# A change to a kernel

A Trainium2 kernel in raw Bass. Each change is traced through the code before it is run; then its result is given, and at the end why.

## The inputs

From the reference program:

~~~python
D_MODEL = 1024
BATCH = 1
SEQ = 256
DEPTH = 2
MEM_LEN = 256
ROPE_THETA = 500000.0
ROPE_FRAC = 4
LN_EPS = 1e-5
NEG_INF = -1e30
DEEPNORM_ALPHA = (2 * DEPTH) ** 0.25
DEEPNORM_BETA = (8 * DEPTH) ** -0.25
A_HEADS = 4
A_QK_DIM = D_MODEL // 32
A_V_DIM = 2 * A_QK_DIM
A_QBLK = 128
B_HEADS = 6
B_HEAD_DIM = D_MODEL // 16
B_GROUPS = ((128, 1), (512, 4), (2048, 16))
C_HEADS = 4
C_K_DIM = 3 * D_MODEL // 64
C_V_DIM = 3 * D_MODEL // 32
C_GATE_RANK = 16
C_GATE_TAU = 16.0
C_CHUNK = 16
IN_SPLITS = (
    A_HEADS * 2 * A_QK_DIM, A_HEADS * 2 * A_QK_DIM, A_HEADS * A_V_DIM,
    B_HEADS * B_HEAD_DIM, B_HEADS * B_HEAD_DIM, B_HEADS * B_HEAD_DIM,
    C_HEADS * C_K_DIM, C_HEADS * C_K_DIM, C_HEADS * C_V_DIM, C_HEADS * C_V_DIM,
    C_GATE_RANK,
)
IN_BOUNDS = tuple(int(c) for c in np.cumsum((0,) + IN_SPLITS))
IN_COLS = IN_BOUNDS[-1]
VALUE_SLOTS = (2, 5, 8)
XA_HEADS = 4
XA_HEAD_DIM = D_MODEL // XA_HEADS
N_EXPERTS = 8
TOP_K = 2
F_MOE = 7 * D_MODEL // 2
~~~

The reference program's inputs, by name, type and shape:

~~~text
x: float32 [1, 256, 1024]
mem: float32 [1, 256, 1024]
positions: int32 [1, 256]
w_in: float32 [2, 1024, 3088]
lam_q1: float32 [2, 32]
lam_k1: float32 [2, 32]
lam_q2: float32 [2, 32]
lam_k2: float32 [2, 32]
diff_norm_g: float32 [2, 64]
gla_wa2: float32 [2, 16, 192]
gla_ba: float32 [2, 192]
gla_norm_g: float32 [2, 96]
w_out: float32 [2, 1024, 1024]
ln_mix_g: float32 [2, 1024]
ln_mix_b: float32 [2, 1024]
xa_wq: float32 [2, 1024, 1024]
xa_wkv: float32 [2, 1024, 2048]
xa_wo: float32 [2, 1024, 1024]
ln_xa_g: float32 [2, 1024]
ln_xa_b: float32 [2, 1024]
ffd_w13: float32 [1, 1024, 5632]
ffd_w2: float32 [1, 2816, 1024]
moe_router: float32 [1, 1024, 8]
moe_w13: float32 [1, 8, 1024, 7168]
moe_w2: float32 [1, 8, 3584, 1024]
ln_ffn_g: float32 [2, 1024]
ln_ffn_b: float32 [2, 1024]
~~~

## The kernel

This version passes the check below. Parts that the changes do not touch are left out, as marked.

~~~python
import math
from contextlib import ExitStack
import numpy as np
import concourse.bass as bass
from concourse import mybir
F32 = mybir.dt.float32
I32 = mybir.dt.int32
F32R = mybir.dt.float32r
ALU = mybir.AluOpType
ACT = mybir.ActivationFunctionType
AX = mybir.AxisListType.X
P = 128
D = 1024
S = 256
T = S // P
KC = D // P
N = 512
DEPTH = 2
ALPHA = (2 * DEPTH) ** 0.25
EPS = 1e-5
NEG = -1e30
THETA = 500000.0
AH, AQ, AV = 4, 32, 64
BH, BD = 6, 64
CH, CK, CV, CR = 4, 48, 96, 16
TAU = 16.0
XH, XD = 4, 256
A_Q, A_K, A_VAL = 0, 256, 512
B_Q, B_K, B_VAL = 768, 1152, 1536
C_Q, C_K, C_VAL, C_G, C_RANK = 1920, 2112, 2304, 2688, 3072
IN_COLS = 3088
F_DENSE = 2816
NE, F_MOE = 8, 3584
EXTRA = 3
ROPE = 8
RAW_SLOTS = 7
DENSE_SLOTS = 5
SPLIT_SLOTS = 3
HALF = KC * N // 2
IN_P, KV_P, OUT_P, Q_P, O_P = 6, 4, 2, 2, 2
MIX_PANELS = IN_P + KV_P + OUT_P + Q_P + O_P
FFN_CHUNKS = -(-F_DENSE // N)
# ... lines 43 to 45 left out
DENSE_HALVES = [(l, n, g) for l in range(DEPTH) for n in range(L1 if l == 0 else MIX_PANELS)
                for g in range(1 if n == L1 - 1 else 2)]
SPLIT_HALVES = [(l, n, g) for l, n, g in DENSE_HALVES if not IN_P <= n < IN_P + KV_P]
HALF_AT = {name: i for i, name in enumerate(DENSE_HALVES)}
SPLIT_AT = {name: i for i, name in enumerate(SPLIT_HALVES)}
HIGH_SLOTS = 5
LAST_SLOTS = 4
# ... lines 53 to 70 left out
HIGH_HOME = high_homes()
HIGH_BEFORE = {name: max((m for m in SPLIT_HALVES[:i] if HIGH_HOME[m] == HIGH_HOME[name]), default=None)
               for i, name in enumerate(SPLIT_HALVES)}
MOE_PAIRS = F_MOE // N
ITEM_HALVES = 6 * MOE_PAIRS
UNITS = 7
TURNED_AT = [4 * n + 11 for n in range(MOE_PAIRS - 1)] + [35]
GATHERED_AT = [37, 40]
SCATTERED_AT = [4, 5, 10, 11]
ADDED_AT = [7, 8, 13, 14]
EXTRAS_AT = [8, 11, 15, 19, 23]
LEVELS = 7
GSTEPS = LEVELS + 2
MAGIC = 1.5 * 2.0 ** 23
# ... lines 85 to 101 left out
    square = np.stack([np.eye(P), i[:, None] < i[None, :], np.ones((P, P)),
                       np.broadcast_to(i[None, :] + 1, (P, P))], 1).astype(np.float32)
# ... lines 104 to 110 left out
def bass_decoder(nc, a, out):
    ctx = ExitStack()
    with ctx:
        def sb(name, shape, dt=F32):
            return ctx.enter_context(nc.sbuf_tensor(name, shape, dt))
        def sem(name):
            return ctx.enter_context(nc.semaphore(name))
        with ExitStack() as scope:
            ring_r = scope.enter_context(nc.sbuf_tensor("ring_r", [P, RAW_SLOTS, HALF], F32R))
# ... lines 120 to 123 left out
        square = sb("square", [P, 4, P])
        ident, before, ones, place = (square[:, n, :] for n in range(4))
# ... lines 126 to 136 left out
        above = sb("above", [P, 2, T, NE, NE])
# ... lines 138 to 148 left out
        with ExitStack() as scope:
            def sbe(name, shape, dt=F32):
                return scope.enter_context(nc.sbuf_tensor(name, shape, dt))
# ... lines 152 to 166 left out
        with ExitStack() as scope:
            def twin(name, shape):
                return scope.enter_context(nc.sbuf_tensor(name, shape, F32R))
# ... lines 170 to 235 left out
        ps = ctx.enter_context(nc.psum_tensor("ps", [P, 8, N], F32))
        x_in, mem_in = sem("x_in"), sem("mem_in")
        pos_in, const_in = sem("pos_in"), sem("const_in")
        ln_in = sem("ln_in")
# ... lines 240 to 281 left out
        logit_psum, chosen_ready = sem("logit_psum"), sem("chosen_ready")
        rank2_psum, count_psum = sem("rank2_psum"), sem("count_psum")
        gate_diff, gate_exp = sem("gate_diff"), sem("gate_exp")
        table_ready = sem("table_ready")
        raw_in = [sem(f"raw_in{s}") for s in range(RAW_SLOTS)]
        hi_ready, lo_ready = sem("hi_ready"), sem("lo_ready")
        half_used = sem("half_used")
        he_split, xe_split = sem("he_split"), sem("xe_split")
        sel_ready, back_ready = sem("sel_ready"), sem("back_ready")
        g_taken, he_ready = sem("g_taken"), sem("he_ready")
        misc_ready = [sem(f"misc_ready{b}") for b in range(2)]
        misc_taken = [sem(f"misc_taken{b}") for b in range(2)]
        y_high, y_split = sem("y_high"), sem("y_split")
        scattered = [sem(f"scattered{b}") for b in range(2)]
        added = [sem(f"added{b}") for b in range(2)]
        acc_init = sem("acc_init")
        out_done = sem("out_done")
        last_added, mean_ready = sem("last_added"), sem("mean_ready")
        warm_set = sem("warm_set")
        vstep = sem("vstep")
        sstep = sem("sstep")
        pstep = sem("pstep")
        CONSTS = 14
        POWERS = 3 + 3 * T
        KV_ACT, KV_DVE = 6, 2
        TURN = {"x0": 0, "mem": 1}
        for l in range(DEPTH):
            for n, name in enumerate(("k", "mix", "x1", "q", "xa", "x2", "x3")):
                TURN[name, l] = 2 + 7 * l + n
        def acc_use(l, n):
            return l * L1_ACC + (n if n < IN_P else n - KV_P)
        def w_panel(l, n):
            def cols(w, c0, width=N):
                return w.rearrange("(c p) n -> p c n", p=P)[:, :, c0:c0 + width]
            for w, count in ((a["w_in"][l], IN_P), (a["xa_wkv"][l], KV_P), (a["w_out"][l], OUT_P),
                             (a["xa_wq"][l], Q_P), (a["xa_wo"][l], O_P)):
                if n < count:
                    return cols(w, n * N)
                n -= count
            if n < 2 * FFN_CHUNKS:
                width = min(N, F_DENSE - n // 2 * N)
# ... lines 323 to 326 left out
        def dense_src(l, n, g):
            src = w_panel(l, n)
            c = 2 if n >= L1 - W2_P else 4
            return src[:, c * g:c * (g + 1), :]
        def dense_view(buffer, l, n, g):
            _, c, w = dense_src(l, n, g).shape
            return buffer[:, 0:c * w].rearrange("p (c n) -> p c n", c=c)
        def raw_half(l, n, g):
            return dense_view(ring[:, HALF_AT[l, n, g] % DENSE_SLOTS, :], l, n, g)
        def high_half(l, n, g):
            home = HIGH_HOME[l, n, g]
            return high_split[home] if home in high_split else dense_view(high[home], l, n, g)
        def as_high(view, l, n, g):
            return view.rearrange("p (s t) n -> p s t n", s=2) if HIGH_HOME[l, n, g] in high_split else view
        def high_chunk(l, n, g, c):
            view = high_half(l, n, g)
            return view[:, c // 2, c % 2, :] if HIGH_HOME[l, n, g] in high_split else view[:, c, :]
        def low_half(l, n, g):
            return dense_view(ring_r[:, HALF_AT[l, n, g] % DENSE_SLOTS, :], l, n, g)
        def half_view(buffer, q, slots):
            return buffer[:, q % slots, :].rearrange("p (c n) -> p c n", c=4 if q < 4 * MOE_PAIRS else 2)
        def piece_bank(i):
            return (1, 1, 5, 7, 5, 2, 3, 1)[i]
        def piece_out(i):
            n, t = divmod(i, 2)
            return k_mem[:, t, n * N:(n + 1) * N] if n < 2 else v_mem[:, t, (n - 2) * N:(n - 1) * N]
        def score_view(u, i):
            if u < 4:
                return ps[:, 4 + i, 0:P * (u % 2 + 1)]
            j, t = divmod(i, 2)
            return ps[:, 4 + 2 * j, P * t:P * (2 * t + 1)]
        def wait_used(engine, index):
            l, n, g = DENSE_HALVES[index]
            if n == L1 - 1:
                engine.wait_ge(w2_ready, T)
            elif g == 0 or n >= L1 - W2_P:
                own = sum(1 for m, k, c in DENSE_HALVES[:index + 1] if (c == 0 or k >= L1 - W2_P) and k != L1 - 1)
                engine.wait_ge(dense_used, own)
            elif IN_P <= n < IN_P + KV_P:
                engine.wait_ge(kv_psum, 2 * KV_P * l + 2 * (n - IN_P) + 2)
            else:
                u = acc_use(l, n)
                engine.wait_ge(acc_ready[2 * (u % 2) + 1], u // 2 + 1)
        def level_bank(s):
            return 5 if s % 2 else 7
        def cross_bank(t, i):
            return ps[:, 4 + 2 * t + i // 2, i % 2 * S:(i % 2 + 1) * S]
        block = ctx.enter_context(nc.Block())
        @block.sync
        def _(sp):
            sp.dma_start(x[:, :, :], a["x"][0].rearrange("(t p) d -> p t d", p=P)).then_inc(x_in, 16)
            sp.dma_start(square[:, :, :], a["square"]).then_inc(x_in, 16)
            def load_ln(k):
                l, s = divmod(k, 3)
                g, b = (("ln_mix_g", "ln_mix_b"), ("ln_xa_g", "ln_xa_b"), ("ln_ffn_g", "ln_ffn_b"))[s]
                if k:
                    sp.wait_ge(ln_done, T * k)
                for n, w in enumerate((g, b)):
                    sp.dma_start(ln_gb[:, n, :], a[w][l:l + 1, :].to_broadcast([P, D])).then_inc(ln_in, 16)
            def dense(l, n):
                for g in range(1 if n == L1 - 1 else 2):
                    at = HALF_AT[l, n, g]
                    if at >= DENSE_SLOTS:
                        wait_used(sp, at - DENSE_SLOTS)
                    sp.dma_start(raw_half(l, n, g), dense_src(l, n, g)).then_inc(dense_in[at % DENSE_SLOTS], 16)
            for l in range(DEPTH):
                for n in range(L1 if l == 0 else MIX_PANELS):
                    dense(l, n)
                    if l == 0 and n == 1:
                        sp.dma_start(mem_tok, a["mem"][0].rearrange("(t p) d -> p t d", p=P)).then_inc(mem_in, 16)
                    if n == IN_P + KV_P + OUT_P - 1:
                        load_ln(3 * l)
                    if n == MIX_PANELS - 1:
                        load_ln(3 * l + 1)
                    if n == L1 - 1:
                        load_ln(3 * l + 2)
            def item_half(q, i, e):
                if q < 4 * MOE_PAIRS:
                    c0 = (q // 2 % 2) * F_MOE + q // 4 * N
                    r = 4 * (q % 2)
                    src = a["moe_w13"][0, e].rearrange("(c p) n -> p c n", p=P)[:, r:r + 4, c0:c0 + N]
                else:
                    r = 2 * (q - 4 * MOE_PAIRS)
                    src = a["moe_w2"][0, e].rearrange("(c p) n -> p c n", p=P)[:, r:r + 2, :]
                sp.dma_start(half_view(ring, q, RAW_SLOTS), src).then_inc(raw_in[q % RAW_SLOTS], 16)
            def item_halves(i, e, first=0):
                for q in range(first, ITEM_HALVES):
                    sp.wait_ge(lo_ready, ITEM_HALVES * i + (q - RAW_SLOTS + 1))
                    item_half(q, i, e)
            for q in range(RAW_SLOTS - 1):
                if q < DENSE_SLOTS:
                    last = max(i for i in range(len(DENSE_HALVES)) if i % DENSE_SLOTS == q)
                else:
                    last = max(HALF_AT[name] for name in SPLIT_HALVES if HIGH_HOME[name] == "ring")
                wait_used(sp, last)
                item_half(q, 0, 0)
            load_ln(5)
            item_half(RAW_SLOTS - 1, 0, 0)
            item_halves(0, 0, RAW_SLOTS)
            with sp.Fori(1, NE) as i:
                item_halves(i, i)
            sp.wait_ge(table_ready, 1)
            n_items = sp.value_load(table_i[0:1, 0:1], min_val=NE, max_val=NE + EXTRA)
            with sp.If(n_items > NE):
                with sp.Fori(NE, n_items) as i:
                    e = sp.value_load(table_i[0:1, bass.ds(i - (NE - 1), 1)], min_val=0, max_val=NE - 1)
                    item_halves(i, e)
            for t in range(T):
                sp.wait_ge(ln_done, T * 5 + t + 1)
                sp.dma_start(out[0].rearrange("(t p) d -> p t d", p=P)[:, t, :], acc[:, t, :]).then_inc(out_done, 16)
            sp.wait_ge(out_done, 16 * T)
        @block.gpsimd
        def _(pool):
            pool.memset(above[:, 0, :, :, :], 1.0).then_inc(warm_set, 1)
            pool.memset(mhalf[:, :], -0.5).then_inc(pstep, 1)
            pool.memset(cpad[:, :, :, CK:64], 0.0).then_inc(pstep, 1)
            pool.wait_ge(pstep, 2)
            def clear(parity):
                pool.memset(qk[:, parity, :, :], 0.0).then_inc(zeros_ready, 1)
            def power(k, c):
                pool.wait_ge(var_ready, k + 1)
                pool.tensor_tensor(rstd[:, c], var[:, c], mhalf[:, c], ALU.pow).then_inc(rstd_ready, 1)
            for l in range(DEPTH):
                pool.wait_ge(dec_diff, l + 1)
                clear(1)
                power(POWERS * l, slice(0, 8))
                pool.wait_ge(gate_silu, l + 1)
                for t in range(T):
                    gate = h[:, t, C_G:C_RANK].rearrange("p (h k) -> p h k", h=CH)
                    pool.tensor_tensor(gate, gate, g_c[:, l, :].unsqueeze(1).to_broadcast([P, CH, CV]), ALU.mult)\
                        .then_inc(gate_scaled, 1)
                pool.wait_ge(pv_done, UNITS * (l + 1))
                clear(0)
                for t in range(T):
                    power(POWERS * l + 1 + t, slice(4 * t, 4 * t + 4))
                for n in range(3 * T):
                    power(POWERS * l + 3 + n, slice(n % T, n % T + 1))
        @block.scalar
        def _(act):
            step = [0]
            def done(ins):
                step[0] += 1
                ins.then_inc(sstep, 1)
                act.wait_ge(sstep, step[0])
            def take(l, n, t, dst, signal):
                u = acc_use(l, n)
                b = 2 * (u % 2) + t
                act.wait_ge(acc_ready[b], u // 2 + 1)
                act.copy(dst, ps[:, b, :]).then_inc(signal, 1)
                act.wait_ge(signal, signal_count[signal.name] + 1)
                signal_count[signal.name] += 1
                act.sem_inc(acc_taken[b], 1)
            signal_count = {h_act.name: 0, q_act.name: 0}
            def turn(m, dst, tiles=range(T)):
                for t in tiles:
                    b = 2 * t
                    act.wait_ge(tp_ready[b], m + 1)
                    act.copy(dst[:, 0:4, t * P:(t + 1) * P],
                             ps[:, 4 + b, :].rearrange("p (c s) -> p c s", c=4)).then_inc(tp_taken[b], 1)
            dense_splits = [0]
            def turn_split(m, tiles=range(T)):
                for t in tiles:
                    for g in range(2):
                        act.wait_ge(tp_ready[2 * t + g], m + 1)
                        act.copy(x_hi[:, 4 * g:4 * g + 4, t * P:(t + 1) * P],
                                 ps[:, 4 + 2 * t + g, :].rearrange("p (c s) -> p c s", c=4)).then_inc(x_split, 1)
            def split_high(count):
                for _ in range(count):
                    k = dense_splits[0]
                    name = SPLIT_HALVES[k]
                    at = HALF_AT[name]
                    act.wait_ge(dense_in[at % DENSE_SLOTS], 16 * (at // DENSE_SLOTS + 1))
                    if HIGH_BEFORE[name]:
                        wait_used(act, HALF_AT[HIGH_BEFORE[name]])
                    act.copy(high_half(*name), as_high(raw_half(*name), *name)).then_inc(dense_hi, 1)
                    dense_splits[0] += 1
            def take_piece(l, i):
                act.wait_ge(kv_psum, 2 * KV_P * l + i + 1)
                act.copy(piece_out(i), ps[:, piece_bank(i), :]).then_inc(kv_act, 1)
            for n, (dst, src) in enumerate((
                (pos_i[:, :], a["positions"][0].rearrange("(t p) -> p t", p=P)),
                (rows[:, :], a["rows"]),
            )):
                act.dma_start(dst, src, allow_slow_non_contiguous=(n == 0)).then_inc(pos_in, 16)
            turn_split(TURN["x0"], (0,))
            def high(q, i, first=False):
                act.wait_ge(raw_in[q % RAW_SLOTS], 96 * i + 16 * (q // RAW_SLOTS + 1))
                if not first:
                    act.wait_ge(half_used, ITEM_HALVES * i + (q + 1))
                act.copy(w_hi[:, q % SPLIT_SLOTS, :], ring[:, q % RAW_SLOTS, :]).then_inc(hi_ready, 1)
            split_high(2)
            turn_split(TURN["x0"], (1,))
            split_high(2)
            for dst, src in (
                (mask_a[:, :, :], a["mask_a"]), (mask_b[:, :, :], a["mask_b"]), (level[:, :, :], a["level"]),
                (lamv[:, :, 0, :], a["lam_q1"].unsqueeze(0).to_broadcast([P, DEPTH, AQ])),
                (lamv[:, :, 1, :], a["lam_k1"].unsqueeze(0).to_broadcast([P, DEPTH, AQ])),
                (lamv[:, :, 2, :], a["lam_q2"].unsqueeze(0).to_broadcast([P, DEPTH, AQ])),
                (lamv[:, :, 3, :], a["lam_k2"].unsqueeze(0).to_broadcast([P, DEPTH, AQ])),
                (g_a[:, :, :], a["diff_norm_g"].unsqueeze(0).to_broadcast([P, DEPTH, AV])),
                (g_c[:, :, :], a["gla_norm_g"].unsqueeze(0).to_broadcast([P, DEPTH, CV])),
                (ba[:, :, :], a["gla_ba"].unsqueeze(0).to_broadcast([P, DEPTH, CH * CK])),
                (wa2[:, :, :], a["gla_wa2"].rearrange("l r n -> r l n")),
                (w_router[:, :, :], a["moe_router"][0].rearrange("(c p) e -> p c e", p=P)),
            ):
                act.dma_start(dst, src).then_inc(const_in, 16)
            for l in range(DEPTH):
                act.dma_start(w_rank[:, l, :, :], a["w_in"][l].rearrange("(c p) n -> p c n", p=P)[:, :, C_RANK:])\
                    .then_inc(const_in, 16)
            act.wait_ge(angles, 1)
            act.activation(trig[:, :, :, :], angr[:, :, :, :], ACT.Sin).then_inc(trig_ready, 1)
            for l in range(DEPTH):
                for n in range(IN_P):
# ... lines 540 to 542 left out
                    if n == 1:
                        split_high(4)
                    if 2 <= n < IN_P - 2:
                        split_high(2)
                    if l == 0 and n == 1:
                        turn(TURN["mem"], memT)
# ... lines 549 to 574 left out
                def exps(u):
                    act.wait_ge(max_ready, UNITS * l + u + 1)
                    for i in range(4):
                        w = P * ((u if u < 4 else i) % 2 + 1)
                        ins = act.activation(s4[:, u % 2, i, 0:w], s4[:, u % 2, i, 0:w], ACT.Exp,
                                             bias=nmax[:, u % 2, i:i + 1], accum_out=sums[:, 4 * u + i:4 * u + i + 1])
                    ins.then_inc(probs_ready, 1)
# ... lines 582 to 607 left out
                act.activation(h[:, :, C_G:C_RANK], h[:, :, C_G:C_RANK], ACT.Silu).then_inc(gate_silu, 1)
                split_high(1)
                take_piece(l, 5)
                act.wait_ge(level_ready, (GSTEPS - 1) * l + 4)
                split_high(1)
                take_piece(l, 6)
                act.wait_ge(level_scores, GSTEPS * (l + 1))
# ... lines 615 to 620 left out
                act.wait_ge(level_ready, (GSTEPS - 1) * (l + 1))
                split_high(1)
                turn(TURN["k", l], kT)
                turn_split(TURN["mix", l])
                take_piece(l, 7)
                split_high(2)
                turn_split(TURN["x1", l], (0,))
                split_high(3)
                def cross_exps(t):
                    act.wait_ge(xmax_ready, T * l + t + 1)
                    for i in range(XH):
                        ins = act.activation(s4[:, t, i, :], cross_bank(t, i), ACT.Exp, bias=nmax[:, t, i:i + 1],
                                             scale=XD ** -0.5, accum_out=sums[:, 4 * t + i:4 * t + i + 1])
                    ins.then_inc(xp_ready, 1)
                def cross_turned(t):
                    act.wait_ge(xturn_ready, T * l + t + 1)
                    act.copy(pT_cross, ps[:, 4 + 2 * t:6 + 2 * t, :].rearrange("p b (c s) -> p (b c) s", c=4))\
                        .then_inc(xturn_taken, 1)
                def take_q(n):
                    take(l, IN_P + KV_P + OUT_P + n, 0, q_tok[:, 0, n * N:(n + 1) * N], q_act)
# ... lines 641 to 643 left out
                turn(TURN["q", l], xT, (0,))
                split_high(2)
                cross_exps(0)
                split_high(1)
                cross_turned(0)
                turn(TURN["q", l], xT, (1,))
                split_high(1)
                turn_split(TURN["xa", l], (0,))
                cross_exps(1)
# ... lines 653 to 667 left out
                if l == 0:
                    for n in range(FFN_CHUNKS + 1):
                        if n < FFN_CHUNKS:
                            w = min(N, F_DENSE - n * N)
                            for t in range(T):
# ... lines 673 to 679 left out
                                if n == 0 and t == 0:
                                    turn_split(TURN["x2", l], (1,))
                            split_high(2)
                        if n >= 1:
                            m = n - 1
# ... lines 685 to 690 left out
                        if n < FFN_CHUNKS:
                            split_high(2)
                    split_high(2 * W2_P - 1 - 2)
                    turn_split(TURN["x3", l], (0,))
                    split_high(2)
            act.wait_ge(gate_diff, 1)
            act.activation(rmx[:, 2, :], rmx[:, 2, :], ACT.Exp).then_inc(gate_exp, 1)
            def misc(j, i, dst, groups, signal):
                q = 2 + j
                b, uses = q % 2, q // 2
                act.wait_ge(misc_ready[b], (uses + 1) if j < 0 else 5 * i + (uses + 1))
                act.copy(dst, ps[:, 6 + b, 0:groups * P].rearrange("p (c s) -> p c s", c=groups)).then_inc(signal, 1)
            def gather_high(i, j, g):
                misc(j + g, i, xe_hi[:, 4 * g:4 * g + 4, :], 4, xe_split)
# ... lines 705 to 707 left out
            def take_y(i):
                act.wait_ge(half_used, ITEM_HALVES * i + (ITEM_HALVES + SPLIT_SLOTS))
                for n in range(2):
                    act.copy(y_hi[:, n * N:(n + 1) * N], ps[:, 4 + n, :]).then_inc(y_high, 1)
            def item(i, first=False):
# ... lines 713 to 727 left out
                misc(9, i, backT[:, :].rearrange("p (c s) -> p c s", c=2), 2, misc_taken[1])
            item(0, first=True)
            act.wait_ge(table_ready, 1)
            n_items = act.value_load(table_i[0:1, 0:1], min_val=NE, max_val=NE + EXTRA)
# ... lines 732 to 743 left out
        def _(dve):
            step = [0]
            def done(ins):
                step[0] += 1
                ins.then_inc(vstep, 1)
                dve.wait_ge(vstep, step[0])
            signal_count = {h_dve.name: 0, q_dve.name: 0}
            def take(l, n, t, dst, signal):
                u = acc_use(l, n)
                b = 2 * (u % 2) + t
                dve.wait_ge(acc_ready[b], u // 2 + 1)
                dve.tensor_copy(dst, ps[:, b, :]).then_inc(signal, 1)
                signal_count[signal.name] += 1
                dve.wait_ge(signal, signal_count[signal.name])
                dve.sem_inc(acc_taken[b], 1)
            def turn(m, dst, tiles=range(T)):
                for t in tiles:
                    b = 2 * t + 1
                    dve.wait_ge(tp_ready[b], m + 1)
                    dve.tensor_copy(dst[:, 4:8, t * P:(t + 1) * P],
                                    ps[:, 4 + b, :].rearrange("p (c s) -> p c s", c=4)).then_inc(tp_taken[b], 1)
            def norm_of(columns, width):
                done(dve.tensor_scalar(var[:, columns], var[:, columns], 1.0 / width, EPS, ALU.mult, ALU.add))
                dve.sem_inc(var_ready, 1)
# ... lines 768 to 781 left out
            def residual(l, n0, n, t):
                u = acc_use(l, n0 + n)
                b = 2 * (u % 2) + t
                dve.wait_ge(acc_ready[b], u // 2 + 1)
                xs = x[:, t, n * N:(n + 1) * N]
                done(dve.scalar_tensor_tensor(xs, xs, ALPHA, ps[:, b, :], ALU.mult, ALU.add))
                dve.sem_inc(acc_taken[b], 1)
                done(dve.bn_stats(stats[:, t, n, :], xs))
            x_turns, dense_splits = [0], [0]
            def turn_split(m, tiles=range(T), low_into=None):
                for t in tiles:
                    for g in range(2):
                        x_turns[0] += 1
                        at = (slice(None), slice(4 * g, 4 * g + 4), slice(t * P, (t + 1) * P))
                        dve.wait_ge(x_split, x_turns[0])
                        into = x_lo[at] if low_into is None else low_into[t][:, 4 * g:4 * g + 4, :]
                        dve.tensor_tensor(into, ps[:, 4 + 2 * t + g, :].rearrange("p (c s) -> p c s", c=4),
                                          x_hi[at].bitcast(F32), ALU.subtract).then_inc(tp_taken[2 * t + g], 1)
            def split_low(count):
                for _ in range(count):
                    k = dense_splits[0]
                    name = SPLIT_HALVES[k]
                    dve.wait_ge(dense_hi, k + 1)
                    dve.tensor_tensor(as_high(low_half(*name), *name), as_high(raw_half(*name), *name),
                                      high_half(*name).bitcast(F32), ALU.subtract).then_inc(dense_lo, 1)
                    dense_splits[0] += 1
            def take_piece(l, i):
                dve.wait_ge(kv_psum, 2 * KV_P * l + i + 1)
                dve.tensor_copy(piece_out(i), ps[:, piece_bank(i), :]).then_inc(kv_dve, 1)
            def low(q, i):
                dve.wait_ge(hi_ready, ITEM_HALVES * i + (q + 1))
                dve.tensor_tensor(w_lo[:, q % SPLIT_SLOTS, :], ring[:, q % RAW_SLOTS, :],
                                  w_hi[:, q % SPLIT_SLOTS, :].bitcast(F32), ALU.subtract).then_inc(lo_ready, 1)
            turn_split(TURN["x0"], (0,))
            split_low(2)
            turn_split(TURN["x0"], (1,))
            split_low(2)
            dve.wait_ge(pos_in, 32)
            done(dve.tensor_copy(pos[:, :], pos_i[:, :]))
            done(dve.tensor_tensor(ang[:, 0, :, :], pos[:, :].unsqueeze(2).to_broadcast([P, T, ROPE]),
                                   freq.unsqueeze(1).to_broadcast([P, T, ROPE]), ALU.mult))
            done(dve.tensor_scalar(ang[:, 1, :, :], ang[:, 0, :, :], 1.0 / (2 * math.pi), MAGIC, ALU.mult, ALU.add))
            done(dve.tensor_scalar(ang[:, 1, :, :], ang[:, 1, :, :], MAGIC, None, ALU.subtract))
            af = ang[:, :, :, :].rearrange("p a t f -> p a (t f)")
            for c in PI2:
                done(dve.scalar_tensor_tensor(af[:, 0, :], af[:, 1, :], -c, af[:, 0, :], ALU.mult, ALU.add))
            done(dve.tensor_scalar(angr[:, 0, :, :], ang[:, 0, :, :], math.pi, -math.pi, ALU.min, ALU.max))
            rf = angr[:, :, :, :].rearrange("p a t f -> p a (t f)")
            done(dve.scalar_tensor_tensor(rf[:, 1, :], rf[:, 0, :], -1.0, rf[:, 0, :], ALU.mult, ALU.min))
            done(dve.tensor_scalar(angr[:, 1, :, :], angr[:, 1, :, :], math.pi / 2, None, ALU.add))
            dve.sem_inc(angles, 1)
            def rope(base, heads, width, pairs, stride):
                v = h[:, :, base:base + heads * width].rearrange("p t (h k) -> p t h k", k=width)
                x1, x2 = v[:, :, :, 0:pairs], v[:, :, :, pairs:2 * pairs]
                shape = [P, T, heads, pairs]
# ... lines 837 to 846 left out
            for l in range(DEPTH):
                lam_init = 0.8 - 0.6 * math.exp(-0.3 * l)
                for n in range(IN_P):
                    if l == 1 and n == 0:
                        layer_norm(2, x, 1)
                        split_low(1)
                        turn_split(TURN["x3", l - 1], (1,))
                    take(l, n, 1, h[:, 1, n * N:(n + 1) * N], h_dve)
                    if n < IN_P - 2:
                        split_low(2)
                    if l == 0 and n == 1:
                        turn(TURN["mem"], memT)
# ... lines 859 to 882 left out
                def masked_max(u):
                    U = UNITS * l + u
# ... lines 885 to 897 left out
                    if u < 4:
                        w = P * (u % 2 + 1)
                        done(dve.tensor_reduce(nmax[:, u % 2, :], s4[:, u % 2, :, 0:w], AX, ALU.max, negate=True))
                    else:
                        for t in range(T):
                            ins = dve.tensor_reduce(nmax[:, u % 2, t::2], s4[:, u % 2, t::2, 0:P * (t + 1)], AX, ALU.max,
                                                    negate=True)
                        done(ins)
                    dve.sem_inc(max_ready, 1)
# ... lines 907 to 922 left out
                def level_exponents(v):
                    half = (P // 2) >> v
                    bv = qk[:, 1, 0, :].rearrange("p (n w) -> p n w", w=2 * half)
                    dve.tensor_tensor(dec[:, v, :].rearrange("p (n w) -> p n w", w=2 * half), bv,
                                      bv[:, :, half - 1:half].to_broadcast([P, 2 * S // (2 * half), 2 * half]),
                                      ALU.subtract)
# ... lines 929 to 987 left out
                def dilated_output():
                    done(dve.reciprocal(rsum[:, 16:28], sums[:, 16:28]))
                    for t in range(T):
                        rv = rsum[:, 16 + t:28:2].unsqueeze(2).to_broadcast([P, BH, BD])
                        done(dve.tensor_tensor(o_tok[:, t, S:S + BH * BD].rearrange("p (h k) -> p h k", h=BH),
                                               ps[:, 1 - t, 0:BH * BD].rearrange("p (h k) -> p h k", h=BH), rv, ALU.mult))
# ... lines 994 to 1070 left out
                def take_q(n):
                    take(l, IN_P + KV_P + OUT_P + n, 1, q_tok[:, 1, n * N:(n + 1) * N], q_dve)
                def cross_max(t):
                    dve.wait_ge(xs_ready, T * l + t + 1)
                    banks = ps[:, 4 + 2 * t:6 + 2 * t, :].rearrange("p b (i s) -> p (b i) s", i=2)
                    done(dve.tensor_reduce(nmax[:, t, :], banks, AX, ALU.max, negate=True))
                    done(dve.tensor_scalar(nmax[:, t, :], nmax[:, t, :], XD ** -0.5, None, ALU.mult))
                    dve.sem_inc(xmax_ready, 1)
                def cross_output(t):
                    dve.wait_ge(xp_ready, T * l + t + 1)
                    done(dve.reciprocal(rsum[:, 4 * t:4 * t + 4], sums[:, 4 * t:4 * t + 4]))
                    dve.wait_ge(xo_ready, T * l + t + 1)
                    for g in range(2):
                        ins = dve.tensor_tensor(
                            o_xa[:, t, g * N:(g + 1) * N].rearrange("p (h k) -> p h k", h=2),
                            ps[:, t + 2 * g, :].rearrange("p (h k) -> p h k", h=2),
                            rsum[:, 4 * t + 2 * g:4 * t + 2 * g + 2].unsqueeze(2).to_broadcast([P, 2, XD]), ALU.mult)
                    done(ins)
                    dve.sem_inc(xo_taken, 1)
# ... lines 1090 to 1171 left out
            def over(v):
                return v.unsqueeze(2).to_broadcast(full)
# ... lines 1174 to 1188 left out
            def select(i):
                for t in range(T):
                    ins = dve.tensor_scalar(sel[:, t, :], place, slot[:, t, bass.ds(i, 1)], None, ALU.is_equal)
                ins.then_inc(sel_ready, 1)
# ... lines 1193 to 1201 left out
            dve.sem_inc(y_split, 2)
            def misc_low(j, i, hi, lo, split, count):
                b = j % 2
                dve.wait_ge(split, count)
                dve.tensor_tensor(lo, ps[:, 6 + b, :].rearrange("p (c s) -> p c s", c=4), hi.bitcast(F32),
                                  ALU.subtract).then_inc(misc_taken[b], 1)
            def gather_low(i, j, g, count):
                misc_low(j + g, i, xe_hi[:, 4 * g:4 * g + 4, :], xe_lo[:, 4 * g:4 * g + 4, :], xe_split, count)
            for g in range(2):
# ... lines 1211 to 1243 left out
            def take_y(i):
                for n in range(2):
                    dve.wait_ge(y_high, 2 * i + (n + 1))
                    dve.tensor_tensor(y_lo[:, n * N:(n + 1) * N], ps[:, 4 + n, :], y_hi[:, n * N:(n + 1) * N].bitcast(F32),
                                      ALU.subtract).then_inc(y_split, 1)
            def add_up(i, part, last_banks=False):
                t, n = divmod(part, 2)
                bank = n if last_banks and t == 1 else 4 + n
                dve.wait_ge(scattered[n], 2 * i + (t + 1))
                xs = acc[:, t, n * N:(n + 1) * N]
                dve.scalar_tensor_tensor(xs, ps[:, bank, :], gates[:, t, bass.ds(i, 1)], xs, ALU.mult, ALU.add)\
                    .then_inc(added[n], 1)
            def item(i, first=False):
                for q in range(SPLIT_SLOTS if first else 0, ITEM_HALVES):
# ... lines 1258 to 1281 left out
                    if q in GATHERED_AT:
                        g = GATHERED_AT.index(q)
                        gather_low(i, 7, g, 2 * i + (g + 3))
            item(0, first=True)
            n_items = dve.value_load(table_i[0:1, 0:1], min_val=NE, max_val=NE + EXTRA)
            last = dve.value_load(table_i[0:1, 4:5], min_val=NE - 1, max_val=NE + EXTRA - 1)
# ... lines 1288 to 1290 left out
            for part in range(2 * T):
                add_up(last, part, last_banks=True)
            for n in range(2):
                dve.wait_ge(added[n], 2 * last + 2)
# ... lines 1295 to 1301 left out
        def _(pe):
            def turn_tile(m, src, t):
                for g in range(2):
                    b = 2 * t + g
                    if m:
                        pe.wait_ge(tp_taken[b], m)
                    for c in range(4):
                        k = 4 * g + c
                        ins = pe.transpose(ps[:, 4 + b, c * P:(c + 1) * P], src[:, t, k * P:(k + 1) * P], ident)
                    ins.then_inc(tp_ready[b], 1)
            def turned(m, t):
                for b in (2 * t, 2 * t + 1):
                    pe.wait_ge(tp_taken[b], m + 1)
            HI_LO = ((0, 0), (1, 0), (0, 1))
            def raw_ready(l, n, g):
                at = HALF_AT[l, n, g]
                pe.wait_ge(dense_in[at % DENSE_SLOTS], 16 * (at // DENSE_SLOTS + 1))
            def part_ready(l, n, g, m):
                if m == 0:
                    pe.wait_ge(dense_hi, SPLIT_AT[l, n, g] + 1)
                if m == 2:
                    pe.wait_ge(dense_lo, SPLIT_AT[l, n, g] + 1)
            STEPS = 24
            def gemm(l, n, tiles=range(T), steps=range(STEPS)):
                u = acc_use(l, n)
                _, _, w = w_panel(l, n).shape
                for t in tiles:
                    b = 2 * (u % 2) + t
                    if u >= 2 and steps[0] == 0:
                        pe.wait_ge(acc_taken[b], u // 2)
                    for step in steps:
                        g, m, c = step // 12, step // 4 % 3, step % 4
                        if t == 0 and c == 0:
                            part_ready(l, n, g, m)
                        p, q = HI_LO[m]
                        k = 4 * g + c
                        if p == 1 and MIX_PANELS - O_P <= n < MIX_PANELS:
                            lhs = xa_lo[t][:, k, :]
                        else:
                            lhs = (x_hi, x_lo)[p][:, k, t * P:(t + 1) * P]
                        weights = low_half(l, n, g)[:, c, :] if q else high_chunk(l, n, g, c)
                        ins = pe.matmul(ps[:, b, 0:w], lhs, weights, start=(step == 0), stop=(step == STEPS - 1))
                        if t == T - 1 and step == 11:
                            ins.then_inc(dense_used, 1)
                    if steps[-1] == STEPS - 1:
                        ins.then_inc(acc_ready[b], 1)
            def gemm_pair(l, n, t):
                gemm(l, n, (t,))
                gemm(l, n + 1, (t,))
            def piece(l, i, chunks=range(KC)):
                n, t = divmod(i, 2)
                if chunks[0] == 0:
                    if i == 0:
                        pe.wait_ge(acc_taken[1], acc_use(l, 4) // 2 + 1)
                    if i == 1:
                        pe.wait_ge(kv_act, KV_ACT * l + 1)
                    if i == 4:
                        pe.wait_ge(kv_act, KV_ACT * l + 2)
                    if i == 7:
                        pe.wait_ge(dilated_taken, l + 1)
                for k in chunks:
                    g, c = divmod(k, 4)
                    if c == 0 and t == 0:
                        raw_ready(l, IN_P + n, g)
                    ins = pe.matmul(ps[:, piece_bank(i), :], memT[:, k, t * P:(t + 1) * P],
                                    raw_half(l, IN_P + n, g)[:, c, :], start=(k == 0), stop=(k == KC - 1))
                    if k == 3 and t == 1:
                        ins.then_inc(dense_used, 1)
                if chunks[-1] == KC - 1:
                    ins.then_inc(kv_psum, 1)
            pe.wait_ge(warm_set, 1)
            warm = above[:, 0, :, :, :].rearrange("p t e f -> p (t e f)")
            for _ in range(22):
                pe.matmul(ps[:, 0, 0:P], warm, warm, start=True, stop=True)
            pe.wait_ge(x_in, 32)
            for t in range(T):
                turn_tile(TURN["x0"], x, t)
            for l in range(DEPTH):
                if l == 0:
                    turned(TURN["x0"], 0)
                    gemm_pair(l, 0, 0)
                    turned(TURN["x0"], 1)
                else:
                    turned(TURN["x3", l - 1], 0)
                    gemm(l, 0, (0,))
                    gemm(l, 1, (0,), range(20))
                    pe.wait_ge(ln_done, T * 3 * l)
                    turn_tile(TURN["x3", l - 1], x, 1)
                    gemm(l, 1, (0,), range(20, STEPS))
                    turned(TURN["x3", l - 1], 1)
                gemm_pair(l, 0, 1)
                if l == 0:
                    pe.wait_ge(mem_in, 16)
                    for t in range(T):
                        turn_tile(TURN["mem"], mem_tok, t)
                for n in range(2, IN_P):
                    gemm(l, n)
                if l == 0:
                    for t in range(T):
# ... lines 1401 to 1409 left out
                def turn_heads(r, bank):
                    for c in range(2):
                        blk = 2 * r + c
                        for t in range(T):
                            if blk < 4:
                                src = h[:, t, blk * P:(blk + 1) * P]
                            elif blk < 10:
                                src = h[:, t, B_Q + (blk - 4) * P:B_Q + (blk - 3) * P]
                            else:
                                src = cpad[:, t, 2 * (blk - 10):2 * (blk - 9), :].rearrange("p h k -> p (h k)")
                            ins = pe.transpose(ps[:, bank, (2 * c + t) * P:(2 * c + t + 1) * P], src, ident)
                    return ins
# ... lines 1422 to 1431 left out
                for t in range(T):
                    ins = pe.matmul(ps[:, 2, t * CH * CK:(t + 1) * CH * CK], rankT[:, t * P:(t + 1) * P], wa2[:, l, :],
                                    start=True, stop=True)
                ins.then_inc(z_psum, 1)
                for b in range(4):
                    pe.wait_ge(tr_sb[b], (2 if b < 3 else 1) * (l + 1))
                def scores(u):
                    pe.wait_ge(score_taken, 4 * (UNITS * l + u)) if u or l else None
                    for i in range(4):
# ... lines 1441 to 1447 left out
                        ins = pe.matmul(score_view(u, i), q[r0:r0 + rn, t * P:(t + 1) * P], k[r0:r0 + rn, 0:w],
                                        start=True, stop=True)
                    ins.then_inc(scores_ready, 1)
                def turn_probs(u):
                    U = UNITS * l + u
# ... lines 1453 to 1609 left out
                def turn_q(t):
                    pe.wait_ge((q_act, q_dve)[t], Q_P * (l + 1))
                    turn_tile(TURN["q", l], q_tok, t)
                def cross_scores(t, heads=range(XH)):
                    turned(TURN["q", l], t)
                    for i in heads:
                        for c in range(2):
                            ins = pe.matmul(cross_bank(t, i), xT[:, 2 * i + c, t * P:(t + 1) * P], kT[:, 2 * i + c, :],
                                            start=(c == 0), stop=(c == 1))
                    if heads[-1] == XH - 1:
                        ins.then_inc(xs_ready, 1)
                def cross_turn(t):
                    pe.wait_ge(xp_ready, T * l + t + 1)
                    for i in range(XH):
                        for kt in range(T):
                            blk = 2 * i + kt
                            ins = pe.transpose(ps[:, 4 + 2 * t + blk // 4, (blk % 4) * P:(blk % 4 + 1) * P],
                                               s4[:, t, i, kt * P:(kt + 1) * P], ident)
                    ins.then_inc(xturn_ready, 1)
                def cross_values(t):
                    pe.wait_ge(xturn_taken, T * l + t + 1)
                    for i in range(XH):
                        for kt in range(T):
                            ins = pe.matmul(ps[:, t + 2 * (i // 2), (i % 2) * XD:(i % 2 + 1) * XD], pT_cross[:, 2 * i + kt, :],
                                            v_mem[:, kt, i * XD:(i + 1) * XD], start=(kt == 0), stop=(kt == 1))
                    ins.then_inc(xo_ready, 1)
                def turn_xa(t):
                    pe.wait_ge(xo_taken, T * l + t + 1)
                    turn_tile(TURN["xa", l], o_xa, t)
                def turn_x(name, norm, t):
                    pe.wait_ge(ln_done, T * norm + t + 1)
                    turn_tile(TURN[name, l], x, t)
# ... lines 1642 to 1672 left out
                    def turn_chunk(m):
                        for t in range(T):
                            pe.wait_ge(hg_ready, 2 * m + t + 1)
                            if m >= 2:
                                pe.wait_ge(hT_sb[t], m - 1)
                            for c in range(min(4, F_DENSE // P - 4 * m)):
                                ins = pe.transpose(ps[:, 4 + 2 * (m % 2) + t, c * P:(c + 1) * P],
                                                   hg[:, m % 2, t, c * P:(c + 1) * P], ident)
                            ins.then_inc(hT_psum[t], 1)
# ... lines 1682 to 1727 left out
                    def router(t):
                        for k in range(KC):
                            ins = pe.matmul(ps[:, 4, t * NE:(t + 1) * NE], xT[:, k, t * P:(t + 1) * P],
                                            w_router[:, k, :], start=(k == 0), stop=(k == KC - 1))
                        ins.then_inc(logit_psum, 1)
# ... lines 1733 to 1738 left out
            pe.matmul(ps[:, 5, NE:2 * NE], before, chosen[:, 1, :], start=True, stop=False)
            pe.matmul(ps[:, 5, NE:2 * NE], ones, chosen[:, 0, :], start=False, stop=True).then_inc(rank2_psum, 1)
            def misc_bank(j, i):
                q = 2 + j
                b, uses = q % 2, q // 2
                if j >= 0:
                    pe.wait_ge(misc_taken[b], 5 * i + uses)
                return b
            def gather(i, j, g, count):
                pe.wait_ge(sel_ready, count)
                b = misc_bank(j, i)
                for c in range(4):
                    for t in range(T):
                        k = 4 * g + c
                        ins = pe.matmul(ps[:, 6 + b, c * P:(c + 1) * P], x[:, t, k * P:(k + 1) * P], sel[:, t, :],
                                        start=(t == 0), stop=(t == T - 1))
                ins.then_inc(misc_ready[b], 1)
            def turn_item(n, i, j):
                pe.wait_ge(he_ready, MOE_PAIRS * i + (n + 2))
                b = misc_bank(j, i)
                for c in range(4):
                    ins = pe.transpose(ps[:, 6 + b, c * P:(c + 1) * P], hge[:, n % 2, c * P:(c + 1) * P], ident)
                ins.then_inc(misc_ready[b], 1)
            for g in range(2):
                gather(0, g - 2, g, 1)
            pe.matmul(ps[:, 4, 32:32 + NE], ones, chosen[:, 0, :], start=True, stop=False)
            pe.matmul(ps[:, 4, 32:32 + NE], ones, chosen[:, 1, :], start=False, stop=True).then_inc(count_psum, 1)
            pe.sem_inc(half_used, SPLIT_SLOTS)
            def product(q, bank, x_hi, x_lo, c, cols, first, last):
                hi, lo = half_view(w_hi, q, SPLIT_SLOTS), half_view(w_lo, q, SPLIT_SLOTS)
                pe.matmul(ps[:, bank, :], x_hi, hi[:, c, cols], start=first, stop=False)
                pe.matmul(ps[:, bank, :], x_hi, lo[:, c, cols], start=False, stop=False)
                return pe.matmul(ps[:, bank, :], x_lo, hi[:, c, cols], start=False, stop=last)
# ... lines 1772 to 1841 left out
_INS = ["x", "mem", "positions", "w_in", "lam_q1", "lam_k1", "lam_q2", "lam_k2", "diff_norm_g", "gla_wa2", "gla_ba",
        "gla_norm_g", "w_out", "ln_mix_g", "ln_mix_b", "xa_wq", "xa_wkv", "xa_wo", "ln_xa_g", "ln_xa_b",
        "ffd_w13", "ffd_w2", "moe_router", "moe_w13", "moe_w2", "ln_ffn_g", "ln_ffn_b"]
def kernel(**inputs):
# ... lines 1846 to 1851 left out
    for name, value in given.items():
        arrays[f"in_{name}_dram"] = value
        args[name] = nc.dram_tensor(f"in_{name}_dram", value.shape, mybir.dt.from_np(value.dtype),
                                    kind="ExternalInput").ap()
    result = nc.dram_tensor("out_0_dram", (1, S, D), F32, kind="ExternalOutput").ap()
# ... lines 1857 to 1860 left out
~~~

## The check

Each version is built for the chip and then run in the instruction-level simulator with its race detector on. The run must end, and the outputs must be finite and agree with the reference within bounds. A version can fail by a data race, a semaphore race, a deadlock, NaN or inf, wrong values, a read of memory that it has not written, or a refusal by the build. The simulator fills memory that was never written with NaN and refuses most reads of bytes that still belong to an earlier tile. The race detector takes semaphore waits and drains, with what follows from them, as order. Queue order serves between TensorE's matmuls and transposes, except in the row-tile case below; on another engine it does not order a compute instruction's write after an earlier compute instruction's read, whatever the distance. It also counts as data races, when nothing orders them, two engines on one PSUM bank and 32-partition quadrant, reads included; two matmuls from different row tiles of one tiling mode into one bank and quadrant; and two Pool instructions in which different Q7 cores both read or both write the same 16 partitions, the cores being counted from each operand's start partition. A wait on an engine's compute instruction covers its earlier compute instructions. Most reads of SBUF or PSUM bytes last written under another tensor's name are refused, padding included.

## Change 1, to the kernel above

~~~diff
--- before.py
+++ after.py
@@ -374,8 +374,10 @@
         block = ctx.enter_context(nc.Block())
         @block.sync
         def _(sp):
-            sp.dma_start(x[:, :, :], a["x"][0].rearrange("(t p) d -> p t d", p=P)).then_inc(x_in, 16)
-            sp.dma_start(square[:, :, :], a["square"]).then_inc(x_in, 16)
+            def load_x(t):
+                sp.dma_start(x[:, t, :], a["x"][0].rearrange("(t p) d -> p t d", p=P)[:, t, :]).then_inc(x_in, 16)
+            load_x(0)
+            sp.dma_start(square[:, 0, :], a["square"][:, 0, :]).then_inc(x_in, 16)
             def load_ln(k):
                 l, s = divmod(k, 3)
                 g, b = (("ln_mix_g", "ln_mix_b"), ("ln_xa_g", "ln_xa_b"), ("ln_ffn_g", "ln_ffn_b"))[s]
@@ -393,6 +395,8 @@
                 for n in range(L1 if l == 0 else MIX_PANELS):
                     dense(l, n)
                     if l == 0 and n == 1:
+                        load_x(1)
+                        sp.dma_start(square[:, 1:4, :], a["square"][:, 1:4, :]).then_inc(x_in, 16)
                         sp.dma_start(mem_tok, a["mem"][0].rearrange("(t p) d -> p t d", p=P)).then_inc(mem_in, 16)
                     if n == IN_P + KV_P + OUT_P - 1:
                         load_ln(3 * l)
@@ -514,9 +518,8 @@
                 if not first:
                     act.wait_ge(half_used, ITEM_HALVES * i + (q + 1))
                 act.copy(w_hi[:, q % SPLIT_SLOTS, :], ring[:, q % RAW_SLOTS, :]).then_inc(hi_ready, 1)
-            split_high(2)
+            split_high(4)
             turn_split(TURN["x0"], (1,))
-            split_high(2)
             for dst, src in (
                 (mask_a[:, :, :], a["mask_a"]), (mask_b[:, :, :], a["mask_b"]), (level[:, :, :], a["level"]),
                 (lamv[:, :, 0, :], a["lam_q1"].unsqueeze(0).to_broadcast([P, DEPTH, AQ])),
@@ -813,9 +816,8 @@
                 dve.tensor_tensor(w_lo[:, q % SPLIT_SLOTS, :], ring[:, q % RAW_SLOTS, :],
                                   w_hi[:, q % SPLIT_SLOTS, :].bitcast(F32), ALU.subtract).then_inc(lo_ready, 1)
             turn_split(TURN["x0"], (0,))
-            split_low(2)
+            split_low(4)
             turn_split(TURN["x0"], (1,))
-            split_low(2)
             dve.wait_ge(pos_in, 32)
             done(dve.tensor_copy(pos[:, :], pos_i[:, :]))
             done(dve.tensor_tensor(ang[:, 0, :, :], pos[:, :].unsqueeze(2).to_broadcast([P, T, ROPE]),
@@ -1370,16 +1372,22 @@
                 if chunks[-1] == KC - 1:
                     ins.then_inc(kv_psum, 1)
             pe.wait_ge(warm_set, 1)
-            warm = above[:, 0, :, :, :].rearrange("p t e f -> p (t e f)")
-            for _ in range(22):
-                pe.matmul(ps[:, 0, 0:P], warm, warm, start=True, stop=True)
+            def keep_warm(count):
+                warm = above[:, 0, :, :, :].rearrange("p t e f -> p (t e f)")
+                for _ in range(count):
+                    pe.matmul(ps[:, 0, 0:P], warm, warm, start=True, stop=True)
+            keep_warm(7)
             pe.wait_ge(x_in, 32)
-            for t in range(T):
-                turn_tile(TURN["x0"], x, t)
+            turn_tile(TURN["x0"], x, 0)
+            keep_warm(9)
             for l in range(DEPTH):
                 if l == 0:
                     turned(TURN["x0"], 0)
-                    gemm_pair(l, 0, 0)
+                    gemm(l, 0, (0,))
+                    gemm(l, 1, (0,), range(12))
+                    pe.wait_ge(x_in, 64)
+                    turn_tile(TURN["x0"], x, 1)
+                    gemm(l, 1, (0,), range(12, STEPS))
                     turned(TURN["x0"], 1)
                 else:
                     turned(TURN["x3", l - 1], 0)
~~~

### Trace

1. The hunks in diff order.
   - SP start: the whole-`x` load and whole-`square` load become `x[:, 0, :]` and `square[:, 0, :]`, each adding 16 to `x_in`.
   - SP dense loop: after `dense(0, 1)`, the loads of `x[:, 1, :]` and `square[:, 1:4, :]` are added, again 16 each on `x_in`.
   - Activation queue: `split_high(2)`, turn, `split_high(2)` becomes `split_high(4)`, turn.
   - Vector queue: the same with `split_low(4)`.
   - PE: 22 warm matmuls into bank 0 become 7 before the wait and 9 after tile 0's turn. Tile 1's turn moves between steps 11 and 12 of `gemm(0, 1, (0,))`, behind `pe.wait_ge(x_in, 64)`.

2. Operands and shapes. `x[:, t, :]` is [128, 1024], and `rearrange("(t p) d -> p t d")[:, t, :]` is [128, 1024]. `square[:, 0, :]` is [128, 128] and matches the source slice; `square[:, 1:4, :]` is [128, 3, 128] on both sides. The partition dimension stays dim 0 throughout. No allocation changes. The operands are legal.

3. Does the SP reordering wait on anything? `dense(0, 0)` uses slots 0 and 1, and `dense(0, 1)` slots 2 and 3. `if at >= DENSE_SLOTS` is false for at = 0..3 with five slots, so `wait_used` is never called. SP therefore issues the two `x_in` loads, four dense loads (on `dense_in[0..3]`) and the two further `x_in` loads with no wait anywhere between them. This rules out an SP deadlock here, and it also means that four DMAs on `x_in` can be in flight together.

4. Splits on the Activation queue. After tile 0's turn, k = 0..3 waits for `dense_in[0..3]` to reach 16, which SP supplies unconditionally. `HIGH_BEFORE` depends on `high_homes`, which is left out. In the old order `gemm_pair(0, 0, 0)` already needed all four halves' high and low parts before PE could reach any `dense_used` increment, because these occur only at `t == T - 1`. So a `HIGH_BEFORE` wait among these four would have stopped the old version as well. Vector follows with `dense_hi` 1..4. No cycle appears.

5. PE interleaving. `gemm(0, 0, (0,))` has u = 0, bank 0. `gemm(0, 1, (0,), range(12))` has u = 1, bank 2: steps 0..11 with g = 0, so parts `dense_hi` 3 and `dense_lo` 3 suffice. It leaves the accumulation open. The turn for t = 1 writes banks 6 and 7 and does not touch bank 2. The remaining steps 12..23 use g = 1 with start false, then `acc_ready[2]` is incremented once, since `steps[-1] == 23` holds only there. `dense_used` rises only for t = 1, in `gemm_pair(0, 0, 1)`, so its count is unchanged. Could the split group lose its accumulated bits? No other matmul touches bank 2 in between; the group stays whole.

6. Tile 1's turn. Activation waits for `tp_ready[2]` and `tp_ready[3]` at 1. Of what the Activation and Vector queues produce, PE needs only tile 0's `tp_taken[0..1]` and the first three halves to reach the turn, all produced before tile 1's turn on both queues. `turned(TURN["x0"], 1)` then waits for `tp_taken[2..3]` at 1, which Vector gives after `split_low(4)`. The mem turn has m = 1 and waits for `tp_taken[b]` at 1. The chain closes without deadlock.

7. Warm matmuls. The 9 later ones write `ps[:, 0, 0:P]`, bank 0, before `gemm(0, 0, (0,))`, which starts bank 0 with start true. Both are on TensorE; MATMULs run in program order by the Trainium skill's TensorE page. Nobody else reads bank 0 before `acc_ready[0]`. `above` is the pool memset covered by `warm_set`. This closes.

8. Late consumers of the new loads. `before` and `ones` are read by PE after `x_in` has reached 64, the total of all four loads, so every byte is present. `x[:, 1, :]` on Vector in `residual` follows `acc_ready`, which comes after PE's wait for 64. `place` in `select` is reached much later, behind PE signals in the same chain. These close.

9. The first wait: `pe.wait_ge(x_in, 32)`. It is meant to say that `x[:, 0, :]` and `square[:, 0, :]` have landed. Who can supply the 32? The semaphore has four DMAs: 16 + 16 + 16 + 16 = 64, with no wait on SP separating the first pair from the second (step 3). The Trainium skill's page on DMA says completion is not FIFO per issuing engine, that each participating engine posts its own +1, and that two in-flight DMAs on one semaphore can satisfy a threshold early. An allowed history: `load_x(0)` has given 15, `square[:, 0, :]` 16, and one engine of `load_x(1)` 1. That makes 32, while eight partitions of `x[:, 0, :]` are still unwritten.

10. Does some other edge order the second pair behind PE's first wait? A closing line would have to hold SP before `load_x(1)` until PE or the first DMAs were done. Between the two there are only the dense loads, with no wait, and these sit on other semaphores. The roughly 4 MiB of weights in front makes the early count unlikely in time, but time is not an order the check accepts.

11. Comparison with other semaphores. `dense_in[s]` gets its second DMA only after `wait_used`, a consequence of the first's use. `load_ln` waits for `ln_done`. `pos_in` is waited for at its full 32. The old `x_in` was also waited for at its full total, 32. So only the new threshold 32 out of 64 is intermediate with later increments unordered against it; the wait for 64 is a full total and is sound.

12. Weighing. Shapes, PSUM groups, banks and the cross-queue chain close. The certain fault is the wait for 32 on `x_in`, which increments of four concurrent DMAs can meet; it exists on every schedule because SP never waits. As a consequence the turn of `x[:, 0, :]` with `ident` is also not ordered after its loads, which could be named a data race, but the wait on a semaphore with competing increments is the root and is met first. The forecast is a semaphore race at `pe.wait_ge(x_in, 32)`.

Verdict before the run: it fails with a semaphore race (chance of passing: 6 in 100).

### Result

The version failed with a semaphore race.

~~~text
SemaphoreRace: PE (I-4399) waits for semaphore $100 x_in >= 32, which can be met by SP (I-52) (incremented it to 16), SP (I-53) (incremented it to 32) and also by SP (I-58) (incremented it to 48), SP (I-59) (incremented it to 64): on hardware the wait may pass after either.
~~~

## Trying a fix

Step 9 found this fault: I-4399 is `pe.wait_ge(x_in, 32)`, I-52 and I-53 are the first pair, I-58 and I-59 the pair after `dense(0, 1)`. SP can order the second pair after the first; its own wait for 32 does so without another semaphore.

~~~diff
--- before.py
+++ after.py
@@ -396,4 +396,5 @@
                     dense(l, n)
                     if l == 0 and n == 1:
+                        sp.wait_ge(x_in, 32)
                         load_x(1)
                         sp.dma_start(square[:, 1:4, :], a["square"][:, 1:4, :]).then_inc(x_in, 16)
~~~

With SP held at 32 until the first pair has landed, the increments to 48 and 64 come after those that PE's wait counts, and after SP's own wait. The first pair and the four dense loads are issued without a wait, so no cycle arises. PE's wait for 64 remains the full total. The remaining risk is a left-out use of `x_in`, or a fault in the moved turn that this race hid. Chance of passing: 90 in 100.

The patched version passed the check.

The run confirms that SP's `sp.wait_ge(x_in, 32)` closes the race and that no further fault shows in the simulator; the patched version was not run on a chip. The patch cures the fault. It gives up the overlap of the two pairs: `load_x(1)`, the rest of `square`, and everything behind them on SP's queue are held until the first pair has landed. The left-out uses of `x_in` were a stated guess.

## Why change 1 failed

The message supplies the rule: a wait that different increments can meet may pass after either. A later increment is safe when it is ordered after the wait, or after the increments that the wait counted. Before the change PE waited for the full total of `x_in`, so no uncounted increment existed.

A chip could be harmed: PE could transpose `x[:, 0, :]` or read `ident` before all bytes landed. The four dense loads issued in between do not order the two pairs across the DMA engines.

The trace in hindsight. The forecast before the first run was right, and for the reported cause. Step 9 decided it, with step 3 showing that SP never waits between the pairs.

The conclusion of step 9 holds, but its sample history does not. By the Trainium skill's page on DMA, a semaphore increment lands only after every earlier write from its engine, so the engine that still owes `load_x(0)` its data cannot yet have given its increment for `square[:, 0, :]`. A history that fits is 15 + 15 + 2 = 32: one engine is still at `load_x(0)`, and two others have already given their increments for `load_x(1)`. One engine of 16 on a 128-partition load covers eight partitions, so eight partitions of `x[:, 0, :]` can indeed be unwritten when the wait passes. Step 10's "roughly 4 MiB" also holds: four halves of 128 × 2048 fp32 are 1 MiB each.

Step 4 rested partly on the left-out `high_homes`, and said so. The first result does not settle that deadlock doubt by itself; the patched version, which keeps the same split order, does, for the simulator. Step 12's possible data race on `x[:, 0, :]` is the same fault and is absent from the patched version.

To carry over. When one group of loads is split into an early and a late part on the same semaphore, check that every late increment is ordered after the early wait, or after the increments which that wait counts; if it is ordered after neither, reaching the intermediate threshold does not show that the early part has landed. Two ways to be safe are that the issuing queue waits for the early total before it issues the late part, or that each part gets its own semaphore, waited for at its full total.
